# A change to a kernel

A Trainium2 kernel in Tile. Each change is traced through the code before it is run; then its result is given, and at the end why.

## The inputs

From the reference program:

~~~python
D_MODEL = 1024
BATCH = 1
SEQ = 512
DEPTH = 1
SB_HEADS = 16
SB_HEAD_DIM = 64
SB_WIDTH = SB_HEADS * SB_HEAD_DIM
RET_HEADS = 4
RET_QK_DIM = 256
RET_V_DIM = 2 * RET_QK_DIM
RET_QK_WIDTH = RET_HEADS * RET_QK_DIM
RET_V_WIDTH = RET_HEADS * RET_V_DIM
N_BRANCH = 2
BLOCK = 128
D_FF = -(-8 * D_MODEL // (3 * 256)) * 256
ROPE_BASE = 10000.0
EPS = 1e-6
N_MOD = 6
IN_SPLITS = (SB_WIDTH, 2 * SB_WIDTH, 3 * SB_WIDTH,
             3 * SB_WIDTH + RET_QK_WIDTH,
             3 * SB_WIDTH + 2 * RET_QK_WIDTH,
             3 * SB_WIDTH + 2 * RET_QK_WIDTH + RET_V_WIDTH,
             3 * SB_WIDTH + 2 * RET_QK_WIDTH + 2 * RET_V_WIDTH)
IN_WIDTH = 3 * SB_WIDTH + 2 * RET_QK_WIDTH + 2 * RET_V_WIDTH + N_BRANCH * D_MODEL
CHUNK = 64
D_MIX = D_MODEL
A_HEADS = 8
A_HEAD_DIM = 64
A_WIDTH = A_HEADS * A_HEAD_DIM
IDX_HEADS = 8
IDX_DIM = 32
TOPK_MAX = 256
B_HEADS = 4
B_KEY_DIM = 64
B_VAL_DIM = 128
B_WIDTH = B_HEADS * B_VAL_DIM
B_KEY_WIDTH = B_HEADS * B_KEY_DIM
def setup_inputs(seed=0):
    out = dict(first_inputs(seed))
    for name, value in second_inputs(seed + 1).items():
        if name != "x":
            out[name + "_2"] = value
    return out
def setup_inputs(seed=0):
    import zlib
    import numpy as np
    out = dict(_drawn_inputs(seed))
    spreads = {}
    factors = {'g_norm1': 2.819,
     'b_branch': 8.0,
     'g_norm2': 2.822,
     'b_gate_2': 8.0,
     'gla_norm_2': 6.794,
     'rel_bias_2': 3.732,
     'norm_ffn_2': 3.945,
     'norm_final_2': 2.834}
    for name, (base, spread) in spreads.items():
        noise = np.random.default_rng([zlib.crc32(name.encode()), seed]).standard_normal(out[name].shape)
        drawn = base * np.exp(spread * noise) if base else spread * noise
        out[name] = jnp.asarray(drawn.astype(out[name].dtype))
    for name, factor in factors.items():
        out[name] = (out[name] * factor).astype(out[name].dtype)
    return out
~~~

## The kernel

This version passes the check below. Parts that the changes do not touch are left out, as marked.

~~~python
from collections import deque
from contextlib import ExitStack, nullcontext
import numpy as np
import concourse.bass as bass
import concourse.tile as tile
from concourse import mybir
F32 = mybir.dt.float32
F32R = mybir.dt.float32r
BF16 = mybir.dt.bfloat16
U8 = mybir.dt.uint8
AF = mybir.ActivationFunctionType
ALU = mybir.AluOpType
PSUM = bass.MemoryType.PSUM
DRAM = bass.MemoryType.DRAM
T = 512
D = 1024
KD = D // 128
FF = 2816
KF = FF // 128
EPS = 1e-6
NEG = -1e30
C_COS, C_SIN, C_DEC, C_RST, C_ONEHOT = 0, 512, 1024, 3072, 3584
C_EYE, C_CHUNK, C_GLA = 3968, 4096, 4224
C_W = 4736
def constants():
    c = np.zeros((128, C_W), np.float32)
    p = np.arange(128)
    t = np.arange(T)
    inv = np.float32(10000.0) ** (-np.arange(0, 256, 2, dtype=np.float32) / np.float32(256))
    ang = inv[:, None] * t.astype(np.float32)[None, :]
    c[:, C_COS:C_COS + T] = np.cos(ang)
    c[:, C_SIN:C_SIN + T] = np.sin(ang)
    dist = t[None, :] - p[:, None]
    for h in range(4):
        lg = np.log(1.0 - 2.0 ** (-5.0 - h))
        c[:, C_DEC + h * T:C_DEC + (h + 1) * T] = np.where(dist >= 0, np.exp(np.maximum(dist, 0) * lg), 0.0) / 16.0
    c[:, C_RST:C_RST + T] = (t % 64 != 0)[None, :]
    i = np.arange(384)
    rel = np.where(i < 256, i - 128, i - 512)
    n = np.abs(rel)
    nf = np.maximum(n, 1).astype(np.float32)
    large = 8 + (np.log(nf / np.float32(8)) / np.float32(np.log(16.0)) * np.float32(8)).astype(np.int32)
    bucket = np.where(rel > 0, 16, 0) + np.where(n < 8, n, np.minimum(large, 15))
    c[0:32, C_ONEHOT:C_ONEHOT + 384] = bucket[None, :] == np.arange(32)[:, None]
    c[:, C_EYE:C_EYE + 128] = np.eye(128)
    c[:, C_CHUNK:C_CHUNK + 128] = np.where(p[None, :] // 64 <= p[:, None] // 64, 0.0, -NEG)
    blk = (p[:, None] // 64 == p[None, :] // 64) & (p[:, None] <= p[None, :])
    c[:, C_GLA:C_GLA + T] = np.tile(blk, (1, 4))
    return c
VECS = [("c", 8), ("b_ada", 48), ("g_norm1", 8), ("b_branch", 16), ("g_norm2", 8), ("g_final", 8),
        ("norm_mix_2", 8), ("gla_norm_2", 4), ("norm_ffn_2", 8), ("b_gate_2", 2)]
VOFF = {}
_o = 0
for _n, _k in VECS:
    VOFF[_n] = _o
    _o += _k
NVEC = _o
SLOTS = {"p": 32, "q": 36, "t": 12, "k": 3, "raw": 3, "wh": 3, "wl": 3}
STEP = 0.65
SB_FILL = (1.14, 1.12, 0.46)
T_FILL = (1.8, 2.35, 0.74)
G_FILL = 2.6
D_FILL = (1.2, 0.65, 0.84)
X_EARLY = 4
N_DIRECT = 2
class Feed:
    def __init__(self):
        self.q = deque()
        self.debt = 0.0
    def add(self, key, gen):
        self.q.append((key, gen))
    def step(self):
        key, gen = self.q[0]
        try:
            self.debt -= next(gen)
        except StopIteration:
            self.q.popleft()
    def fill(self, us):
        self.debt += us
        while self.debt > 0 and self.q:
            self.step()
        if not self.q:
            self.debt = 0.0
    def has(self, key):
        return any(k == key for k, _ in self.q)
    def need(self, key):
        while self.has(key):
            self.step()
        self.debt = max(self.debt, 0.0)
    def drain(self):
        while self.q:
            self.step()
        self.debt = 0.0
def run(gen):
    for _ in gen:
        pass
def build(tc, A, dump=None):
    nc = tc.nc
    with ExitStack() as es:
        P = es.enter_context(tc.tile_pool(name="sb", bufs=1))
        PS = es.enter_context(tc.tile_pool(name="ps", bufs=1, space=PSUM))
        DR = es.enter_context(tc.tile_pool(name="dr", bufs=1, space=DRAM))
        def new(tag, dt=F32):
            return P.tile([128, T], dt, tag=tag, name=tag, bufs=SLOTS[tag])
        def psum(tag):
            n = {"g": 3, "z": 2, "r": 2, "o": 1}[tag]
            return PS.tile([128, T], F32, tag=tag, name="ps_" + tag, bufs=n)
        def wtile(tag, shape, dt):
            return P.tile(shape, dt, tag=tag, name=tag, bufs=SLOTS[tag])
        def small(name, w, dt=F32, bufs=1):
            return P.tile([128, w], dt, tag=name, name=name, bufs=bufs)
        def f(x):
            return x.bitcast(F32)
        def show(name, tiles):
            if dump is not None:
                dump(nc, name, tiles)
        def split(src, hi, lo):
            nc.scalar.copy(hi, src)
            nc.vector.tensor_sub(lo, src, f(hi))
        def split_new(src, tag):
            hi = new(tag, F32R)
            lo = new(tag, F32R)
            split(src, hi, lo)
            return hi, lo
        def mm3(ps, lh, ll, rh, rl, start, stop):
            nc.tensor.matmul(ps, lh, rh, start=start, stop=False)
            nc.tensor.matmul(ps, lh, rl, start=False, stop=False)
            nc.tensor.matmul(ps, ll, rh, start=False, stop=stop)
        low_engine = {"e": nc.vector}
        def weights(w, k0, kn, c0, ncol):
            raw = wtile("raw", [128, kn, ncol], F32)
            nc.sync.dma_start(raw, w[k0 * 128:(k0 + kn) * 128, c0:c0 + ncol].rearrange("(k p) n -> p k n", p=128))
            wh = wtile("wh", [128, kn, ncol], F32R)
            wl = wtile("wl", [128, kn, ncol], F32R)
            nc.scalar.copy(wh, raw)
            low_engine["e"].tensor_tensor(out=wl, in0=raw, in1=f(wh), op=ALU.subtract)
            return wh, wl
        def ksteps(kt, step):
            return [(b, min(step, kt - b)) for b in range(0, kt, step)]
        def gemm(w, kt, c0, X, evac, n0=0, k0w=0, tag="g"):
            ps = [psum(tag) for _ in range(2)]
            for b, kn in ksteps(kt, 4):
                wh, wl = weights(w, k0w + b, kn, c0, 256)
                for n, i in ((n, i) for i in range(kn) for n in range(2)) if kt == 4 else \
                        ((n, i) for n in range(2) for i in range(kn)):
                    s, k = slice(n * 128, n * 128 + 128), b + i
                    mm3(ps[n], wh[:, i, s], wl[:, i, s], X[k][0], X[k][1], b + i == 0, b + i == kt - 1)
                    if b + i == kt - 1:
                        evac(n0 + n, ps[n])
                    yield STEP
        def gemm_tok(w, c0, X, evac):
            ps = [psum("g") for _ in range(2)]
            for k0 in (0, 4):
                wh, wl = weights(w, k0, 4, c0, 256)
                for t in range(4):
                    o = ps[t // 2][:, (t % 2) * 256:(t % 2) * 256 + 256]
                    ts = slice(t * 128, t * 128 + 128)
                    for i in range(4):
                        k = k0 + i
                        xh, xl = X[k]
                        nc.tensor.matmul(o, xh[:, ts], wh[:, i], start=k == 0 and t % 2 == 0, stop=False)
                        nc.tensor.matmul(o, xh[:, ts], wl[:, i], start=False, stop=False)
                        nc.tensor.matmul(o, xl[:, ts], wh[:, i], start=False, stop=k == KD - 1 and t % 2 == 1)
                        if k == KD - 1 and t % 2 == 1:
                            for u in (t - 1, t):
                                evac(u, ps[u // 2][:, (u % 2) * 256:(u % 2) * 256 + 256])
                        yield STEP / 2
        HS = (slice(0, 256), slice(256, 512))
        def gemm_halves(w, kt, c0, ncol, X, evac, mid=None, n0=0):
            step = 1024 // ncol
            nt = ncol // 128
            ws = [weights(w, b, kn, c0, ncol) for b, kn in ksteps(kt, step)]
            for hf in range(2):
                ps = [psum("gz"[hf]) for _ in range(nt)]
                for j, (b, kn) in enumerate(ksteps(kt, step)):
                    wh, wl = ws[j]
                    for n in range(nt):
                        s = slice(n * 128, n * 128 + 128)
                        for i in range(kn):
                            k = b + i
                            mm3(ps[n][:, 0:256], wh[:, i, s], wl[:, i, s], X[k][0][:, HS[hf]], X[k][1][:, HS[hf]],
                                k == 0, k == kt - 1)
                        if k == kt - 1:
                            evac(n0 + n, hf, ps[n][:, 0:256])
                if mid is not None:
                    mid(hf)
        def const(name, off, w, rows=128, eng=None):
            t = new("k")[:, 0:w] if name is None else small(name, w)
            (eng or nc.gpsimd).dma_start(t[0:rows], A["consts"][0:rows, off:off + w])
            return t
        warm = small("warm", 1)
        nc.vector.memset(warm, 0.0)
        nc.scalar.activation(warm, warm, AF.Sigmoid)
        eye = const("eye", C_EYE, 128, eng=nc.scalar)
        vrows = [new("k")[:, 0:128] for _ in range(2)]
        for i, (n, k) in enumerate(VECS):
            o = VOFF[n] - (0 if i < 3 else 64)
            nc.scalar.dma_start(vrows[i > 2][o:o + k], A[n].rearrange("(k p) -> k p", p=128))
        ones = small("ones", 1)
        nc.vector.memset(ones, 1.0)
        half = small("half", 16)
        nc.vector.memset(half, -0.5)
        def rsqrt_cols(out, src, n, scale):
            t = small("ms", 16, bufs=2)
            nc.vector.tensor_scalar(t[:, :n], src, scale, EPS, op0=ALU.mult, op1=ALU.add)
            nc.gpsimd.tensor_tensor(out=out, in0=t[:, :n], in1=half[:, :n], op=ALU.pow)
        def spread(ps, col, c0=0, n=4):
            for t in range(n):
                nc.tensor.matmul(ps[:, t * 128:t * 128 + 128], col[:, c0 + t:c0 + t + 1].to_broadcast([128, 128]), eye,
                                 start=True, stop=True)
        def colsum(ps, c0, srcs, n=4):
            for t in range(n):
                for i, s in enumerate(srcs):
                    nc.tensor.matmul(ps[:, c0 + t:c0 + t + 1], s[:, t * 128:t * 128 + 128], ones[:, 0:1],
                                     start=i == 0, stop=i == len(srcs) - 1)
        w_ada4 = A["w_ada"].rearrange("(k p) (g n) -> p k g n", p=128, n=D)
        def ada_load(k, k0):
            tag = "raw" if k0 == 0 or k % 2 == 0 else "q" if k == 1 else "wl"
            n = 2 if tag == "q" else 4
            rows = []
            for j in range(k0, k0 + 4, n):
                raw = (new(tag) if n == 2 else wtile(tag, [128, 1024], F32)).rearrange("p (k n) -> p k n", n=256)
                for g in range(2):
                    nc.sync.dma_start(raw[:, :, g * 128:g * 128 + 128], w_ada4[:, j:j + n, g, k * 128:(k + 1) * 128])
                rows += [raw[:, i] for i in range(n)]
            return rows
        xr = []
        first = ada_load(0, 0)
        for t in range(4):
            xt = wtile("wh" if t < 3 else "wl", [128, D], F32)
            nc.sync.dma_start(xt, A["x"][t * 128:(t + 1) * 128])
            xr.append(xt)
        cols = small("cols", NVEC)
        def vec_cols(b):
            n = (64, NVEC - 64)[b]
            ps = psum("o")
            nc.tensor.transpose(ps[:, 0:n], vrows[b][0:n], eye[0:n, 0:n])
            nc.vector.tensor_copy(cols[:, 64 * b:64 * b + n], ps[:, 0:n])
        vec_cols(0)
        def col(n, i):
            return cols[:, VOFF[n] + i:VOFF[n] + i + 1]
        cact = small("cact", 8)
        nc.scalar.activation(cact, cols[:, 0:8], AF.Sigmoid)
        nc.vector.tensor_mul(cact, cact, cols[:, 0:8])
        bsc1 = small("bsc1", 8)
        nc.vector.tensor_scalar(bsc1, cols[:, VOFF["b_ada"] + 8:VOFF["b_ada"] + 16], 1.0, None, op0=ALU.add)
        w_in = A["w_in"]
        mod = small("mod", 48)
        def ada_part(raws, acc):
            for k in range(KD):
                w, c = raws[k], cact[:, k:k + 1]
                if k == 0:
                    nc.vector.tensor_scalar(acc, w, c, None, op0=ALU.mult)
                else:
                    nc.vector.scalar_tensor_tensor(out=acc, in0=w, scalar=c, in1=acc, op0=ALU.mult, op1=ALU.add)
        def ada_total(acc):
            ps = psum("o")
            for i in range(2):
                nc.tensor.matmul(ps[:, i:i + 1], acc[:, i * 128:i * 128 + 128], ones[:, 0:1], start=True, stop=True)
            return ps
        def arrive(k):
            raws = (first if k == 0 else ada_load(k, 0)) + ada_load(k, 4)
            wr = [new("q"), new("q")]
            nc.sync.dma_start(wr[0], w_in[k * 128:(k + 1) * 128, 0:512])
            last = nc.sync.dma_start(wr[1][:, 0:256], w_in[k * 128:(k + 1) * 128, 1024:1280])
            acc = new("t")[:, 0:256]
            ada_part(raws, acc)
            return acc, wr, last
        coming = [arrive(0)]
        xT = []
        def x_turn(k):
            ps = psum("rrgggzzr"[k])
            for t in range(4):
                nc.tensor.transpose(ps[:, t * 128:t * 128 + 128], xr[t][:, k * 128:k * 128 + 128], eye)
            xk = new("p")
            nc.scalar.copy(xk, ps)
            xT.append(xk)
        for k in range(X_EARLY):
            x_turn(k)
        ss = small("ss", 4)
        for t in range(4):
            junk = wtile("wl", [128, D], F32)
            if t % 2 == 0:
                nc.scalar.activation(junk, xr[t], AF.Square, accum_out=ss[:, t:t + 1])
            else:
                nc.vector.tensor_tensor_reduce(out=junk, in0=xr[t], in1=xr[t], op0=ALU.mult, op1=ALU.add, scale=1.0,
                                               scalar=0.0, accum_out=ss[:, t:t + 1])
        rx = small("rx", 4)
        rsqrt_cols(rx, ss, 4, 1.0 / D)
        R0 = new("t")
        rps = psum("r")
        spread(rps, rx)
        nc.scalar.copy(R0, rps)
        for k in range(X_EARLY, KD):
            x_turn(k)
        pending = []
        def ada_finish():
            while pending:
                c, acc = pending.pop()
                ps = ada_total(acc)
                nc.vector.tensor_add(mod[:, c:c + 2], ps[:, 0:2], cols[:, VOFF["b_ada"] + c:VOFF["b_ada"] + c + 2])
        def ada_pair(c):
            raws = []
            for k0 in (0, 4):
                raw = wtile("raw", [128, 4, 256], F32)
                nc.sync.dma_start(raw, A["w_ada"][k0 * 128:k0 * 128 + 512, c * 128:c * 128 + 256]
                                  .rearrange("(k p) n -> p k n", p=128))
                raws += [raw[:, i] for i in range(4)]
            acc = small("adaacc", 256, bufs=2)
            ada_part(raws, acc)
            ada_finish()
            pending.append((c, acc))
        ada_left = list(range(16, 48, 2))
        def ada_next():
            if ada_left:
                ada_pair(ada_left.pop(0))
            else:
                ada_finish()
        def norm_mod(x, R, a, shift, out, sl=slice(0, T)):
            t = new("t")[:, sl]
            nc.vector.scalar_tensor_tensor(out=t, in0=x[:, sl], scalar=a, in1=R, op0=ALU.mult, op1=ALU.mult)
            hi, lo = out[0][:, sl], out[1][:, sl]
            if shift is None:
                split(t, hi, lo)
            else:
                nc.scalar.activation(hi, t, AF.Identity, bias=shift)
                nc.vector.scalar_tensor_tensor(out=lo, in0=t, scalar=shift, in1=f(hi), op0=ALU.add, op1=ALU.subtract)
        def pair(tag):
            return new(tag, F32R), new(tag, F32R)
        H = []
        a1 = small("a1", 8)
        acc = [psum("g") for _ in range(3)] + [psum("z") for _ in range(2)] + [psum("r")]
        def modulated(k):
            ps = ada_total(coming[k][0])
            nc.vector.tensor_add(mod[:, k:k + 1], ps[:, 0:1], col("b_ada", k))
            nc.vector.scalar_tensor_tensor(out=a1[:, k:k + 1], in0=ps[:, 1:2], scalar=bsc1[:, k:k + 1],
                                           in1=col("g_norm1", k), op0=ALU.add, op1=ALU.mult)
            H.append(pair("p"))
            if k < N_DIRECT:
                norm_mod(xT[k], R0, a1[:, k:k + 1], mod[:, k:k + 1], H[k])
                return
            t = new("t")
            nc.scalar.activation(t, xn[k], AF.Identity, scale=a1[:, k:k + 1], bias=mod[:, k:k + 1])
            split(t, *H[k])
        xn = {}
        ws = {}
        def w_split(k):
            wr = coming[k][1]
            wh = wtile("wh", [128, 1024], F32R)
            wl = wtile("wl", [128, 1024], F32R)
            for r, o, n in ((wr[0], 0, 512), (wr[1], 512, 256)):
                nc.scalar.copy(wh[:, o:o + n], r[:, 0:n])
                nc.gpsimd.tensor_tensor(out=wl[:, o:o + n], in0=r[:, 0:n], in1=f(wh[:, o:o + n]), op=ALU.subtract)
            ws[k] = wh, wl
        def x_norm(k):
            if k >= N_DIRECT:
                xn[k] = new("p")
                nc.gpsimd.tensor_tensor(out=xn[k], in0=xT[k], in1=R0, op=ALU.mult)
        x_norm(0)
        w_split(0)
        modulated(0)
        x_norm(1)
        coming.append(arrive(1))
        for k in range(KD):
            if k + 2 < KD:
                coming.append(arrive(k + 2))
                x_norm(k + 2)
            if k + 1 < KD:
                w_split(k + 1)
                modulated(k + 1)
            wh, wl = ws[k]
            for n, off in enumerate((0, 128, 512, 640, 256, 384)):
                s = slice(off, off + 128)
                mm3(acc[n], wh[:, s], wl[:, s], H[k][0], H[k][1], k == 0, k == KD - 1)
        last_load = coming[-1][2]
        vec_cols(1)
        show("hT", H)
        xspill = DR.tile([KD, 128, T], F32, name="xspill")
        with tc.issue_after(last_load.ins):
            for k in range(KD):
                nc.sync.dma_start(xspill[k], xT[k])
        def q_stack(ps, out, scale=1.0):
            for e in range(2):
                hr, lr = slice(64 * e, 64 * e + 64), slice(64 - 64 * e, 128 - 64 * e)
                t = new("q", F32R)
                nc.scalar.activation(t[hr], ps[hr], AF.Copy, scale=scale)
                nc.vector.scalar_tensor_tensor(out=t[lr], in0=ps[hr], scalar=scale, in1=f(t[hr]), op0=ALU.mult,
                                               op1=ALU.subtract)
                out.append(t)
        def k_stack(ps, out):
            lo = new("q", F32R)
            for e in range(2):
                hr, lr = slice(64 * e, 64 * e + 64), slice(64 - 64 * e, 128 - 64 * e)
                t = new("q", F32R)
                nc.scalar.copy(t[hr], ps[hr])
                nc.scalar.copy(t[lr], ps[hr])
                nc.vector.tensor_sub(lo[hr], ps[hr], f(t[hr]))
                out.append((t, lo))
        def scores(z, W, ts, qs, ks, h):
            r = slice(64 * (h % 2), 64 * (h % 2) + 64)
            nc.tensor.matmul(z[:, 0:W], qs[h][:, ts], ks[h][0][:, 0:W], start=True, stop=False)
            nc.tensor.matmul(z[:, 0:W], qs[h][r, ts], ks[h][1][r, 0:W], start=False, stop=True)
        def v_stack(tag):
            dst = [new(tag, F32R).rearrange("p (h d) -> p h d", d=128) for _ in range(4)]
            def ev(t, ps):
                p4 = ps.rearrange("p (h d) -> p h d", d=64)
                nc.scalar.copy(dst[t][:, :, 0:64], p4)
                nc.vector.tensor_sub(dst[t][:, :, 64:128], p4, f(dst[t][:, :, 0:64]))
            return dst, ev
        def turn(blocks, rhs, out):
            for j in range(4):
                W = (4 - j) * 128
                tp = psum("r")
                for i in range(j, 4):
                    o, src = tp[:, (i - j) * 128:(i - j) * 128 + 128], blocks[i][:, j * 128:j * 128 + 128]
                    if rhs is None:
                        nc.tensor.transpose(o, src, eye)
                    else:
                        nc.tensor.matmul(o, src, rhs[:, i * 128:i * 128 + 128], start=True, stop=True)
                ah, al = new("t", F32R), new("t", F32R)
                split(tp[:, 0:W], ah[:, 0:W], al[:, 0:W])
                out.append((ah, al))
                yield
        pairbuf = {}
        def weigh(at, vs, h, tag):
            o = psum("o")
            for j in range(4):
                W = (4 - j) * 128
                for p in ((0, 1) if j == 0 else (1, 0)):
                    w = 128 if p == 0 else 64
                    nc.tensor.matmul(o[0:w, j * 128:T], vs[j][:, h % 4, 0:w], at[j][p][:, 0:W],
                                     start=j == 0 and p == 0, stop=j == 3 and p == 0)
            if h % 2 == 0:
                pairbuf["s"] = new("t")
            s = pairbuf["s"]
            low = new("t")
            nc.scalar.copy(low[0:64], o[64:128])
            nc.vector.tensor_add(s[64 * (h % 2):64 * (h % 2) + 64], o[0:64], low[0:64])
            return split_new(s, tag) if h % 2 else None
        bg = Feed()
        low_engine["e"] = nc.vector
        qs, ks, vs = [], [], {}
        def ev_q(n, ps):
            q_stack(ps, qs)
        def ev_k(n, ps):
            k_stack(ps, ks)
        for n in (0, 1):
            ev_q(n, acc[n])
            ev_k(n, acc[2 + n])
        for n in (4, 5):
            ev_q(n, acc[n])
        for g in range(4):
            if g > 1:
                bg.add("qk%d" % g, gemm(w_in, KD, 256 * g, H, ev_q))
            if g > 0:
                bg.add("qk%d" % g, gemm(w_in, KD, 1024 + 256 * g, H, ev_k))
            def later(g=g):
                vs[g], ev = v_stack("q")
                yield from gemm_tok(w_in, 2048 + 256 * g, H, ev)
            bg.add("v%d" % g, later())
        def gates(c0, boff, tag, out):
            def ev(n, ps):
                out[n] = new(tag)
                nc.scalar.activation(out[n], ps, AF.Sigmoid, bias=col("b_branch", boff + n))
            for c in range(4):
                yield from gemm(w_in, KD, c0 + 256 * c, H, ev, n0=2 * c)
        gsb = {}
        bg.add("gsb", gates(9216, 0, "q", gsb))
        def sb_weights(h, out):
            for i in range(4):
                W = (i + 1) * 128
                ts = slice(i * 128, W)
                z = psum("z")
                scores(z, W, ts, qs, ks, h)
                nb = new("t")
                nc.scalar.activation(nb[:, 0:W], z[:, 0:W], AF.Sigmoid, scale=-0.125)
                a = new("q")
                nc.scalar.activation(a[:, 0:W], z[:, 0:W], AF.Sigmoid, scale=0.125)
                for x, fill in ((nb, 1.0), (a, 0.0)):
                    nc.gpsimd.affine_select(out=x[:, ts], in_=x[:, ts], pattern=[[-1, 128]], compare_op=ALU.is_gt,
                                            fill=fill, base=0, channel_multiplier=1)
                pr = new("t")
                nc.vector.tensor_tensor_scan(pr[:, 0:W - 1][:, ::-1], nb[:, 1:W][:, ::-1], nb[:, 1:W][:, ::-1], 1.0,
                                             op0=ALU.mult, op1=ALU.min)
                nc.vector.tensor_mul(a[:, 0:W - 1], a[:, 0:W - 1], pr[:, 0:W - 1])
                out.append(a)
                yield
        osb = []
        prev = None
        for h in range(17):
            cur = None
            if h < 16:
                bg.need("qk%d" % (h // 4))
                cur = []
                for _ in sb_weights(h, cur):
                    bg.fill(SB_FILL[0])
            if h > 0:
                at = []
                for _ in turn(prev, None, at):
                    bg.fill(SB_FILL[1])
                bg.need("v%d" % ((h - 1) // 4))
                bg.fill(SB_FILL[2])
                r = weigh(at, vs[(h - 1) // 4], h - 1, "p")
                if r is not None:
                    osb.append(r)
            prev = cur
        bg.drain()
        low_engine["e"] = nc.vector
        show("osb", osb)
        m1spill = DR.tile([KD, 128, T], F32, name="m1spill")
        def ev_sb(n, ps):
            m = new("t")
            nc.vector.tensor_mul(m, ps, gsb[n])
            nc.gpsimd.dma_start(m1spill[n], m)
        for c in range(4):
            run(gemm(A["w_proj_sb"], KD, 256 * c, osb, ev_sb, n0=2 * c))
        with tc.issue_after(last_load.ins):
            cos = const(None, C_COS, 512, eng=nc.sync)
            sin = const(None, C_SIN, 512, eng=nc.sync)
        P2 = {}
        def rotary(d):
            hold = {}
            def ev(n, ps):
                hold[n] = ps
                if n == 0:
                    return
                p1, p2 = hold[0], hold[1]
                a, b, c, e = new("t"), new("t"), new("t"), new("t")
                nc.vector.tensor_mul(a, p1, cos)
                nc.vector.tensor_mul(c, p1, sin)
                nc.vector.tensor_mul(b, p2, sin)
                nc.vector.tensor_mul(e, p2, cos)
                nc.gpsimd.tensor_tensor(out=a, in0=a, in1=b, op=ALU.subtract)
                nc.gpsimd.tensor_tensor(out=c, in0=c, in1=e, op=ALU.add)
                d[0] = split_new(a, "q")
                d[1] = split_new(c, "q")
            return ev
        def proj_ret(h, orr, last=None):
            for c in range(4):
                wh, wl = weights(A["w_proj_ret"], 4 * h, 4, 256 * c, 256)
                for m in range(2):
                    n = 2 * c + m
                    s = slice(m * 128, m * 128 + 128)
                    ps = psum("g")
                    for k in range(4):
                        mm3(ps, wh[:, k, s], wl[:, k, s], orr[k][0], orr[k][1], k == 0, k == 3)
                    if last is not None:
                        last(n, ps)
                    elif h == 0:
                        P2[n] = new("p")
                        nc.scalar.copy(P2[n], ps)
                    else:
                        nc.vector.tensor_add(P2[n], ps, P2[n])
        def ret_qk(h):
            rq, rk = {}, {}
            run(gemm(w_in, KD, 3072 + 256 * h, H, rotary(rq)))
            ada_next()
            run(gemm(w_in, KD, 4096 + 256 * h, H, rotary(rk)))
            return rq, rk
        rq, rk = ret_qk(0)
        for h in range(4):
            dec = const(None, C_DEC + h * T, T)
            vv = []
            for c in range(2):
                vt = [pair("p") for _ in range(2)]
                def ev_v(t, ps):
                    s = slice((t % 2) * 256, (t % 2) * 256 + 256)
                    split(ps, vt[t // 2][0][:, s], vt[t // 2][1][:, s])
                run(gemm_tok(w_in, 5120 + 512 * h + 256 * c, H, ev_v))
                vv.append(vt)
                if c == 0:
                    ada_next()
            sg = {}
            def ev_g(n, ps):
                s = new("t")
                nc.scalar.activation(s, ps, AF.Sigmoid)
                sg[n] = new("q")
                nc.vector.tensor_mul(sg[n], ps, s)
            sc = []
            for c in range(2):
                run(gemm(w_in, KD, 7168 + 512 * h + 256 * c, H, ev_g, n0=2 * c))
                if c == 0:
                    ada_next()
                    for j in range(4):
                        W = (4 - j) * 128
                        js = slice(j * 128, j * 128 + 128)
                        z = psum("z")
                        for n in range(2):
                            mm3(z[:, 0:W], rk[n][0][:, js], rk[n][1][:, js], rq[n][0][:, j * 128:T], rq[n][1][:, j * 128:T],
                                n == 0, n == 1)
                        s = new("t")
                        nc.vector.tensor_mul(s[:, 0:W], z[:, 0:W], dec[:, 0:W])
                        sh, sl = pair("q")
                        split(s[:, 0:W], sh[:, 0:W], sl[:, 0:W])
                        sc.append((sh, sl))
            of = []
            sq = None
            for e in range(4):
                o = psum("r")
                for j in range(4):
                    W = (4 - j) * 128
                    vh, vl = vv[e // 2][j // 2]
# ... lines 603 to 614 left out
            def ret_norm():
# ... lines 616 to 621 left out
                R = psum("o")
# ... lines 623 to 644 left out
        def ev_merge(n, ps):
            m1 = new("q")
            nc.sync.dma_start(m1, m1spill[n])
            nc.vector.tensor_add(P2[n], ps, P2[n])
            nc.vector.tensor_mul(P2[n], P2[n], gret[n])
            nc.vector.tensor_add(P2[n], P2[n], m1)
            merged[n] = split_new(P2[n], "q")
# ... lines 652 to 654 left out
        def joint(w, kt, X, x, gate, nstat, finish):
            part = [None] * len(nstat)
            tails = [[[] for _ in nstat] for _ in range(2)]
            def upd(n, ps, sl):
                if gate is None:
                    nc.vector.tensor_add(x[n][:, sl], ps, x[n][:, sl])
                else:
                    nc.vector.scalar_tensor_tensor(out=x[n][:, sl], in0=ps, scalar=mod[:, gate + n:gate + n + 1],
                                                   in1=x[n][:, sl], op0=ALU.mult, op1=ALU.add)
            def ev(n, ps):
                upd(n, ps, slice(0, T))
                for i, g in enumerate(nstat):
                    s = new("t")
                    nc.scalar.activation(s, x[n], AF.Square, scale=1.0 if g is None else col(g, n))
                    if part[i] is not None:
                        nc.gpsimd.tensor_tensor(out=s, in0=s, in1=part[i], op=ALU.add)
                    part[i] = s
            def ev_half(n, hf, ps):
                upd(n, ps, HS[hf])
                for i, g in enumerate(nstat):
                    s = new("t")[:, 0:256]
                    nc.scalar.activation(s, x[n][:, HS[hf]], AF.Square, scale=1.0 if g is None else col(g, n))
                    tails[hf][i].append(s)
            def mid(hf):
                st = psum("o")
                for i in range(len(nstat)):
                    colsum(st, 2 * i, [part[i][:, HS[hf]]] + tails[hf][i], 2)
                finish(hf, st)
# ... lines 683 to 688 left out
                def ev6(n, ps):
                    if n == 0:
                        ev(6, ps)
                run(gemm1(w, kt, 768, X, ev6))
                gemm_halves(w, kt, 896, 128, X, ev_half, mid, n0=7)
        def gemm1(w, kt, c0, X, evac):
            ps = psum("g")
            for b, kn in ksteps(kt, 8):
                wh, wl = weights(w, b, kn, c0, 128)
                for i in range(kn):
                    mm3(ps, wh[:, i], wl[:, i], X[b + i][0], X[b + i][1], b + i == 0, b + i == kt - 1)
                yield STEP * kn
            evac(0, ps)
        def rstd(st, c0, out, oc):
            rsqrt_cols(out[:, oc:oc + 2], st[:, c0:c0 + 2], 2, 1.0 / D)
# ... lines 704 to 712 left out
        def fin2(hf, st):
            rc = small("rc", 16, bufs=2)
            rstd(st, 0, rc, 0)
            R = psum("r")
            spread(R, rc, 0, 2)
            for k in range(KD):
                norm_mod(x2[k], R[:, 0:256], a2[:, k:k + 1], mod[:, 24 + k:25 + k], H2[k], HS[hf])
        joint(A["w_out"], KD, merged, x2, 16, [None], fin2)
        show("x2", x2)
        def ffn_hidden(w_a, ca, w_u, cu, X):
            hid = []
            for c in range(11):
                act = {}
                def ev_a(n, ps, sl=slice(0, T)):
                    s = new("t")
                    if n not in act:
                        act[n] = new("t")
                    nc.scalar.activation(s[:, sl], ps, AF.Sigmoid)
                    nc.vector.tensor_mul(act[n][:, sl], ps, s[:, sl])
                def ev_u(n, ps):
                    nc.vector.tensor_mul(act[n], ps, act[n])
                    i = len(hid)
                    hid.append(split_new(act[n], "p" if i < 4 else "q"))
# ... lines 736 to 746 left out
        yspill = DR.tile([KD, 128, T], F32, name="yspill")
        R1 = new("k")
        def fin3(hf, st):
# ... lines 750 to 757 left out
            R = psum("r")
# ... lines 759 to 769 left out
        def ev_qi(n, hf, ps):
            for e in range(4):
                h = 4 * n + e
                if qi[h] is None:
                    qi[h] = new("q", F32R)
                t, r = qi[h], slice(32 * e, 32 * e + 32)
                nc.scalar.copy(t[0:32, HS[hf]], ps[r])
                nc.scalar.copy(t[32:64, HS[hf]], ps[r])
                nc.vector.tensor_sub(t[64:96, HS[hf]], ps[r], f(t[0:32, HS[hf]]))
        gemm_halves(w2, KD, 1536, 256, H3, ev_qi)
        wps = psum("g")
        for k0 in (0, 4):
            raw = wtile("raw", [128, 4, 56], F32)
            nc.sync.dma_start(raw[:, :, 0:40], w2[k0 * 128:k0 * 128 + 512, 1792:1832]
                              .rearrange("(k p) n -> p k n", p=128))
            nc.sync.dma_start(raw[:, :, 40:56], w2[k0 * 128:k0 * 128 + 512, 2856:2872]
                              .rearrange("(k p) n -> p k n", p=128))
            wh = wtile("wh", [128, 4, 96], F32R)
            wl = wtile("wl", [128, 4, 96], F32R)
            nc.gpsimd.memset(f(wh), 0.0)
            nc.gpsimd.memset(f(wl), 0.0)
            split(raw[:, :, 0:40], wh[:, :, 0:40], wl[:, :, 0:40])
            split(raw[:, :, 40:56], wh[:, :, 64:80], wl[:, :, 64:80])
            for i in range(4):
                k = k0 + i
# ... lines 795 to 808 left out
        def index_scores(i):
            W = (i + 1) * 128
            ts = slice(i * 128, W)
            scr = new("q")
            masks[i] = scr
            for h in range(8):
                z = psum("zr"[h % 2])
                nc.tensor.matmul(z[:, 0:W], qi[h][0:96, ts], ki[0:96, 0:W], start=True, stop=True)
                d = new("t")
                nc.scalar.activation(d[:, 0:W], z[:, 0:W], AF.Relu)
# ... lines 819 to 824 left out
                yield 0.65
            nc.vector.tensor_sub(scr[:, ts], scr[:, ts], chunk)
        def topk_rounds(i, n):
            W = (i + 1) * 128
            scr = masks[i]
            for _ in range(n):
                m8 = small("m8", 8, bufs=2)
                tc.keep_in_program_order(nc.vector.max(out=m8, in_=scr[:, 0:W]))
                nc.vector.match_replace(out=scr[:, 0:W], in_to_replace=m8, in_values=scr[:, 0:W], imm_value=-3e38)
        def topk_end(i):
            W = (i + 1) * 128
            ts = slice(i * 128, W)
            scr = masks[i]
            nc.vector.tensor_scalar(scr[:, 0:W], scr[:, 0:W], -2e38, -NEG, op0=ALU.is_gt, op1=ALU.mult)
            nc.vector.tensor_add(scr[:, ts], scr[:, ts], chunk)
        def topk_steps():
            for _ in index_scores(3):
# ... lines 842 to 865 left out
        def ev_og(n, ps):
            s = new("t")
            nc.scalar.activation(s, ps, AF.Sigmoid)
            og[n] = new("q")
            nc.vector.scalar_tensor_tensor(out=og[n], in0=ps, scalar=col("gla_norm_2", n), in1=s, op0=ALU.mult,
                                           op1=ALU.mult)
        def plain(d):
            def ev(n, ps):
                d[n] = new("q")
                nc.scalar.copy(d[n], ps)
            return ev
        vb = []
        def vb_gemm(c):
            if c == 0:
                vb.extend(new("p") for _ in range(4))
            def ev(t, ps):
                nc.scalar.copy(vb[t][:, c * 256:c * 256 + 256], ps)
            yield from gemm_tok(w2, 2344 + 256 * c, H3, ev)
        def gla_gates(out):
# ... lines 885 to 888 left out
            for n in range(2):
                g = psum("o")
                nc.tensor.matmul(g, wgu[64:80, n * 128:n * 128 + 128], wig[64:80], start=True, stop=True)
                bg_ = col("b_gate_2", n)
                ab.append(new("t"))
# ... lines 894 to 927 left out
        def gla_turn(n):
            if n == 0:
                gl["kdT"] = [new("p"), new("p")]
            tp = psum("o")
            for t in range(4):
                nc.tensor.transpose(tp[:, t * 128:t * 128 + 128], kb[n][:, t * 128:t * 128 + 128], eye)
            for t in range(2):
                nc.vector.tensor_copy(gl["kdT"][t].rearrange("p (t c) -> p t c", t=2)[:, :, n * 128:n * 128 + 128],
                                      tp[:, t * 256:t * 256 + 256].rearrange("p (t c) -> p t c", t=2))
        def gla_state(n, c):
# ... lines 938 to 941 left out
            kv = psum("r")
            r = slice(64 * (c % 2), 64 * (c % 2) + 64)
            k0 = ((c // 2) % 2) * 256 + n * 128
            nc.tensor.matmul(kv[:, 0:256], kdT[c // 4][r, k0:k0 + 128], vb[c // 2][r, n * 256:n * 256 + 256],
                             start=True, stop=True)
            dst = st_n[c // 4][:, (c % 4) * 128:(c % 4) * 128 + 128]
            for hh in range(2):
                rr = slice(64 * hh, 64 * hh + 64)
                if c == 0:
                    nc.vector.tensor_copy(dst[rr], kv[rr, hh * 128:hh * 128 + 128])
# ... lines 952 to 955 left out
        def gla_inner(h):
            n, rr = h // 2, slice(64 * (h % 2), 64 * (h % 2) + 64)
            z = psum("r")
            for b in range(4):
                bs = slice(b * 128, b * 128 + 128)
                nc.tensor.matmul(z[:, bs], gl["k", n][rr, bs], qb[n][rr, bs], start=True, stop=True)
            at = new("q")
            nc.gpsimd.memset(at, 0.0)
            nc.vector.copy_predicated(at, gl["mask"], z)
            gl["at", h] = at
        def gla_out(h):
            n, rr = h // 2, slice(64 * (h % 2), 64 * (h % 2) + 64)
            at = gl["at", h]
            o = psum("r")
            for b in range(4):
                bs = slice(b * 128, b * 128 + 128)
                nc.tensor.matmul(o[:, bs], vb[b][:, h * 128:h * 128 + 128], at[:, bs], start=True, stop=False)
                for c in (2 * b, 2 * b + 1):
                    if c == 0:
                        continue
                    s = gl["S", n][(c - 1) // 4][rr, ((c - 1) % 4) * 128:((c - 1) % 4) * 128 + 128]
                    nc.tensor.matmul(o[:, c * 64:c * 64 + 64], s, qb[n][rr, c * 64:c * 64 + 64], start=False,
                                     stop=c == 2 * b + 1)
            oh = new("q")
# ... lines 980 to 989 left out
        def gla_norm(h):
            R = psum("o")
            spread(R, gl["r", h])
            oh = gl["o", h]
            nc.vector.tensor_mul(oh, oh, R)
            nc.gpsimd.tensor_tensor(out=oh, in0=oh, in1=og[h], op=ALU.mult)
            cat[4 + h] = split_new(oh, "q")
# ... lines 997 to 1027 left out
        gps = psum("o")
        nc.tensor.matmul(gps[0:8, 0:384], rel[0:32], onehot[0:32], start=True, stop=True)
        grow = new("t")[:, 0:384]
        nc.vector.tensor_scalar(grow[0:8], gps[0:8, 0:384], -1.0, None, op0=ALU.mult)
        gd = DR.tile([8, 384], F32, name="gd")
# ... lines 1033 to 1035 left out
        gt = DR.tile([8, 129, 384], F32, name="gt")
        nc.gpsimd.dma_start(gt, bass.AP(tensor=gd.tensor, offset=gd.offset, ap=[[384, 8], [0, 129], [1, 384]]))
        qa, ka, va = [], [], {}
        def va_gemm(c):
            va[c], ev = v_stack("p")
            yield from gemm_tok(w2, 1024 + 256 * c, H3, ev)
        def ev_qa(n, ps):
            q_stack(ps, qa, -0.125)
        def ev_ka(n, ps):
            k_stack(ps, ka)
# ... lines 1046 to 1056 left out
        def residual():
            for k in range(KD):
                xk = new("p")
                nc.sync.dma_start(xk, yspill[k])
                nc.vector.scalar_tensor_tensor(out=xk, in0=xk, scalar=col("g_final", k), in1=R1, op0=ALU.mult,
                                               op1=ALU.mult)
                x3.append(xk)
            def ev(n, ps):
                nc.vector.tensor_add(x3[n], ps, x3[n])
            late = [cat[4 + k] for k in range(4)]
            for c in range(4):
                yield from gemm(A["w_out_2"], 4, 256 * c, late, ev, n0=2 * c, k0w=4)
# ... lines 1069 to 1089 left out
        def dsa_weights(h, out, dgs):
            for i in range(4):
                W = (i + 1) * 128
                ts = slice(i * 128, W)
                mb = new("p")
                near = min(W, 256)
# ... lines 1096 to 1099 left out
                z = psum("z")
                scores(z, W, ts, qa, ka, h)
                st = small("smx", 4, bufs=4)
                mn, sm, rs = (st[:, c:c + 1] for c in range(3))
# ... lines 1104 to 1106 left out
                nc.vector.reciprocal(rs, sm)
                nc.scalar.activation(dgs[:, ts], eye, AF.Copy, scale=rs)
                out.append(mb)
                yield
# ... lines 1111 to 1131 left out
        def fin4(hf, st):
            rc = small("rc", 16, bufs=2)
            rstd(st, 0, rc, 0)
            R = psum("r")
            spread(R, rc, 0, 2)
            for k in range(KD):
                norm_mod(x3[k], R[:, 0:256], col("norm_ffn_2", k), None, H4[k], HS[hf])
# ... lines 1139 to 1147 left out
        for b in range(2):
            ps = [psum("g"), psum("g"), psum("g"), psum("o")] if b == 0 else \
                [psum("z"), psum("z"), psum("r"), psum("r")]
            for t in range(4):
                for k in range(4):
                    nc.tensor.matmul(ps[t][:, k * 128:k * 128 + 128], x3[4 * b + k][:, t * 128:t * 128 + 128], eye,
                                     start=k == 0, stop=False)
            held = []
            def products(t, k0, kn, wh, wl):
                ts = slice(t * 128, t * 128 + 128)
                for i in range(kn):
                    k = k0 + i
                    xh, xl = hid[k]
                    nc.tensor.matmul(ps[t], xh[:, ts], wh[:, i], start=False, stop=False)
                    nc.tensor.matmul(ps[t], xh[:, ts], wl[:, i], start=False, stop=False)
                    nc.tensor.matmul(ps[t], xl[:, ts], wh[:, i], start=False, stop=k == KF - 1)
            for k0, kn in ksteps(KF, 2):
                wh, wl = weights(A["w_ffn_down_2"], k0, kn, b * 512, 512)
# ... lines 1166 to 1190 left out
NAMES = ["x", "c", "w_ada", "b_ada", "g_norm1", "w_in", "b_branch", "w_proj_sb", "w_proj_ret", "w_out", "g_norm2",
         "w_ffn_in", "w_ffn_out", "g_final", "norm_mix_2", "w_in_2", "w_gate_up_2", "b_gate_2", "gla_norm_2",
         "w_out_2", "rel_bias_2", "norm_ffn_2", "w_ffn_gate_2", "w_ffn_up_2", "w_ffn_down_2", "norm_final_2"]
def layout(inputs):
    arrays = {}
    for n in NAMES:
        a = np.asarray(inputs[n])
        if n not in ("rel_bias_2", "g_final", "norm_final_2"):
            a = a[0]
        arrays["in_" + n] = np.ascontiguousarray(a)
    arrays["in_consts"] = constants()
    return arrays
def kernel(**inputs):
    import concourse.bacc as bacc
    from concourse.bass_utils import run_bass_kernel_spmd
    arrays = layout(inputs)
    nc = bacc.Bacc("TRN2", target_bir_lowering=False, num_devices=1)
    A = {n[3:]: nc.dram_tensor(n, a.shape, F32, kind="ExternalInput").ap() for n, a in arrays.items()}
    A["out"] = nc.dram_tensor("out", (T, D), F32, kind="ExternalOutput").ap()
    with tile.TileContext(nc) as tc:
        build(tc, A)
    r = run_bass_kernel_spmd(nc, [arrays], core_ids=[0])
    return r.results[0]["out"][None]
~~~

## The check

Each version is built for the chip and then run in the instruction-level simulator with its race detector on. The run must end, and the outputs must be finite and agree with the reference within bounds. A version can fail by a data race, a semaphore race, a deadlock, NaN or inf, wrong values, a read of memory that it has not written, or a refusal by the build. The simulator fills memory that was never written with NaN and refuses most reads of bytes that still belong to an earlier tile. Tile gives a tile its slot at its first write; tiles of one tag take their slots in the order in which the code first writes them, while other ready work may be reordered; a deadlock over slots is found when the kernel is built. The race detector takes semaphore waits and drains, with what follows from them, as order. Queue order serves between TensorE's matmuls and transposes, except in the row-tile case below; on another engine it does not order a compute instruction's write after an earlier compute instruction's read, whatever the distance. It also counts as data races, when nothing orders them, two engines on one PSUM bank and 32-partition quadrant, reads included; two matmuls from different row tiles of one tiling mode into one bank and quadrant; and two Pool instructions in which different Q7 cores both read or both write the same 16 partitions, the cores being counted from each operand's start partition. A wait on an engine's compute instruction covers its earlier compute instructions. Most reads of SBUF or PSUM bytes last written under another tensor's name are refused, padding included.

## Change 1, to the kernel above

~~~diff
--- before.py
+++ after.py
@@ -55,7 +55,7 @@
     VOFF[_n] = _o
     _o += _k
 NVEC = _o
-SLOTS = {"p": 32, "q": 36, "t": 12, "k": 3, "raw": 3, "wh": 3, "wl": 3}
+SLOTS = {"p": 32, "q": 28, "t": 12, "k": 3, "raw": 5, "wh": 2, "wl": 2}
 STEP = 0.65
 SB_FILL = (1.14, 1.12, 0.46)
 T_FILL = (1.8, 2.35, 0.74)
~~~

### Trace

1. The diff has one hunk, the `SLOTS` line. "q" goes from 36 to 28 slots of [128, 512] fp32, 2 KiB per partition each. "raw" goes from 3 to 5 slots of 4 KiB. "wh" and "wl" each go from 3 to 2 slots of 4 KiB. "p", "t" and "k" stay. No shape, index, PSUM tag or engine changes. Every user of these tags through `new` and `wtile` is touched.

2. Space: q gives back 8 × 2 = 16 KiB, wh and wl give back 4 KiB each, and raw takes 2 × 4 = 8 KiB. The net is 16 KiB less per partition, so the "no space" suspicion closes.

3. "raw", first trips: `ada_load(0, 0)` takes one tile of 4 × 256 fp32, and `arrive(0)` takes another through `ada_load(0, 4)`. More slots only relax the waits on this tag, and the order of first writes stays the same. Nothing arises here.

4. "wh", first users in code order: `xt = wtile("wh" if t < 3 else "wl", [128, D], F32)` for t = 0..3, each first written by `nc.sync.dma_start(xt, A["x"][...])`.
   - t = 0 takes wh slot 0.
   - t = 1 takes wh slot 1.
   - t = 2 needs a third wh slot. The count is now 2, so it must wait until xr[0] or xr[1] is released.
   - t = 3 takes wl slot 0.

5. Can xr[0] or xr[1] be released before xr[2] is written? A release depends on all accessors of the tile. Those of xr[0] are the transposes in `x_turn(k)` for k = 0..7, `nc.tensor.transpose(ps[:, t * 128:...], xr[t][:, k * 128:...], eye)`, and the `AF.Square` pass. Those of xr[1] are the same eight turns and `tensor_tensor_reduce`. So x_turn(7) must have read both.

6. Could reordering run all t = 0 and t = 1 transposes ahead of every t = 2 one? The PSUM tags decide it. `psum("rrgggzzr"[k])` gives tag r to turns 0, 1 and 7, and `rps = psum("r")` stands between them. Tag r has 2 slots.
   - Turn 0 takes r slot 0 and turn 1 takes r slot 1.
   - rps is the third r tile. It needs turn 0's or turn 1's bank released, which needs `nc.scalar.copy(xk, ps)` over all 512 columns, and so the t = 2 transpose of xr[2].
   - x_turn(7) takes the fourth r tile, first written after rps.
   
   rps also depends on data from xr[2]: `spread(rps, rx)` reads rx, made from `ss`, whose column 2 comes from xr[2].

7. The cycle is therefore: the DMA into xr[2] waits for the release of xr[0] or xr[1]; that release waits for x_turn(7); x_turn(7) waits for an r bank behind rps and turns 0 and 1; those need xr[2]. All of these lines are printed. No schedule breaks it, because tiles of one tag are first written in code order. This is a deadlock over slots, found when the kernel is built.

8. "wl": xr[3] takes one slot. The junk tiles `junk = wtile("wl", [128, D], F32)` rotate through the other, each released after its single write. Two slots suffice here. `arrive(1)` loads k = 1 with tag "q" for k0 = 0 and with "wl" for `ada_load(1, 4)`? The tag expression with k0 = 4, k = 1 gives "q" for both halves; "wl" is used for k = 3, 5, 7 with k0 = 4. Those come after the xr uses. No separate certain fault is shown here.

9. "wh" and "wl" in `gemm_halves`: `ws = [weights(...) for b, kn in ksteps(kt, step)]` holds all weights across both halves. For `gemm_halves(w2, KD, 1536, 256, H3, ev_qi)` step is 4, giving 2 pairs, which fit. For `gemm_halves(w, kt, 896, 128, ...)` step is 8. With kt = 8 that is 1 pair. With kt = 22 it would be 3 pairs, but the branch and the FFN call are partly left out (joint), so this is not relied on.

10. "q" later: `hid.append(split_new(act[n], "p" if i < 4 else "q"))` runs over 11 × 2 = 22 entries. Entries 4..21 are 18 pairs, 36 q tiles, exactly the old count. In the last FFN, `products` reads `hid[k]` for every k in each of `for b in range(2)`, so all 36 stay live until b = 1. With 28 slots the 29th tile, the first of pair 18, finds none free. Part of ffn_hidden is left out, but the appended tags are printed, and this too is a deadlock over slots.

11. Ranking: the wh cycle of steps 4 to 7 is met first and is certain on every schedule. The q shortage of step 10 lies behind it and is of the same kind. No race, stale read or wrong value can come before it, since slot waits stop the build. The forecast is that the build reports a deadlock, at the load of the third x tile.

Verdict before the run: it deadlocks (chance of passing: 1 in 100).

### Result

The version deadlocked.

~~~text
DeadlockException: Deadlock detected!
Tile wh_91 (needed by I-92, InstDMACopy from kernel.py::231) is waiting for a slot of tag 'wh' (without tag= or offset=, a tile's tag is its name) of pool 'sb' (bufs=2); all of that tag's slots are held by wh_87, wh_89.
Tile raw_358 (needed by I-359, InstDMACopy from kernel.py::224) is waiting for a slot of tag 'raw' (without tag= or offset=, a tile's tag is its name) of pool 'sb' (bufs=5); all of that tag's slots are held by raw_221, raw_243, raw_246, raw_299, raw_355.
Tile k_3884 (needed by I-3885, InstDMACopy from kernel.py::189) is waiting for a slot of tag 'k' (without tag= or offset=, a tile's tag is its name) of pool 'sb' (bufs=3); all of that tag's slots are held by k_3707, k_3709, k_69.
If the tiles on a line above must be live at the same time, raise bufs= for their tag or give some of them another tag.
  line 1210, in kernel: with tile.TileContext(nc) as tc:
~~~

## Trying a fix

Steps 4 to 7 found it: wh_91 is xr[2], its two slots held by wh_87 and wh_89, xr[0] and xr[1]. Step 10's 36 q tiles stay short. Step 9's `gemm_halves` likely takes three pairs; the final `held` may too. Raw's two extra slots can carry the third pair.

~~~diff
--- before.py
+++ after.py
@@ -56,5 +56,5 @@
     _o += _k
 NVEC = _o
-SLOTS = {"p": 32, "q": 28, "t": 12, "k": 3, "raw": 5, "wh": 2, "wl": 2}
+SLOTS = {"p": 32, "q": 36, "t": 12, "k": 3, "raw": 5, "wh": 2, "wl": 2}
 STEP = 0.65
 SB_FILL = (1.14, 1.12, 0.46)
@@ -128,9 +128,9 @@
             nc.tensor.matmul(ps, ll, rh, start=False, stop=stop)
         low_engine = {"e": nc.vector}
-        def weights(w, k0, kn, c0, ncol):
+        def weights(w, k0, kn, c0, ncol, tags=("wh", "wl")):
             raw = wtile("raw", [128, kn, ncol], F32)
             nc.sync.dma_start(raw, w[k0 * 128:(k0 + kn) * 128, c0:c0 + ncol].rearrange("(k p) n -> p k n", p=128))
-            wh = wtile("wh", [128, kn, ncol], F32R)
-            wl = wtile("wl", [128, kn, ncol], F32R)
+            wh = wtile(tags[0], [128, kn, ncol], F32R)
+            wl = wtile(tags[1], [128, kn, ncol], F32R)
             nc.scalar.copy(wh, raw)
             low_engine["e"].tensor_tensor(out=wl, in0=raw, in1=f(wh), op=ALU.subtract)
@@ -170,5 +170,6 @@
             step = 1024 // ncol
             nt = ncol // 128
-            ws = [weights(w, b, kn, c0, ncol) for b, kn in ksteps(kt, step)]
+            ws = [weights(w, b, kn, c0, ncol, ("wh", "wl") if b < 2 * step else ("raw", "raw"))
+                  for b, kn in ksteps(kt, step)]
             for hf in range(2):
                 ps = [psum("gz"[hf]) for _ in range(nt)]
@@ -228,5 +229,5 @@
         first = ada_load(0, 0)
         for t in range(4):
-            xt = wtile("wh" if t < 3 else "wl", [128, D], F32)
+            xt = wtile(("wh", "wh", "raw", "wl")[t], [128, D], F32)
             nc.sync.dma_start(xt, A["x"][t * 128:(t + 1) * 128])
             xr.append(xt)
@@ -1163,5 +1164,6 @@
                     nc.tensor.matmul(ps[t], xl[:, ts], wh[:, i], start=False, stop=k == KF - 1)
             for k0, kn in ksteps(KF, 2):
-                wh, wl = weights(A["w_ffn_down_2"], k0, kn, b * 512, 512)
+                wh, wl = weights(A["w_ffn_down_2"], k0, kn, b * 512, 512,
+                                 ("raw", "raw") if k0 % 6 == 4 else ("wh", "wl"))
                 if k0 < KF - 6:
                     for t in range(4):
~~~

xr[2] now takes a raw slot, so no x tile waits for x_turn(7). A third weight pair takes two raw slots and leaves three for loads, as before the change. Slot space is 202 KiB per partition, equal to the kernel that passed: nine 4 KiB slots and 36 q slots. The risk is a left-out line that holds three wh or wl tiles some other way; a pass is likelier than not. Chance of passing: 77 in 100.

The patched version passed the check.

The run confirms that moving xr[2] to "raw" breaks the wait of the third x load; the patched version was not run on a chip. The patch cures the fault and keeps raw 5, wh 2 and wl 2, but gives up the whole "q" cut and with it the net saving of 16 KiB. Restoring "q" and moving the third weight pairs were not tested alone, and the need for those pairs was guessed partly at left-out lines.

## Why change 1 failed

Tiles of one tag get slots in code order at their first write, as the section on the check says. So a tag needs a slot for each tile that must be live together. Before the change three "wh" slots held all three x tiles there. The "raw" and "k" lines likely follow: `R0 = new("t")` is never written, so later `acc` tiles cannot start and `vec_cols(1)` is stuck.

On a chip. The build stops while the instructions are being ordered, so no program exists and nothing reaches a chip.

The trace in hindsight. Steps 4 to 7 decided it: the message confirms the wait of step 4 and its two holders, and the cycle of steps 5 to 7 follows from the printed code. Step 8 is false in "with tag "q" for k0 = 0": `ada_load` gives "raw" when `k0 == 0`; for k = 1 only k0 = 4 gives "q". Step 10's "the first of pair 18" holds only if 18 is the index in `hid`: 28 slots hold 14 pairs, so the 29th tile opens the 15th "q" pair, `hid` entry 18. Its count of 18 pairs and 36 tiles is right. That shortage was not run by itself, and the patched version has 36 "q" slots, so step 10 stays open. So does step 9: the patched version gives a third pair "raw" slots, and no run tested it without them.

To carry over. When a change lowers a tag's slot count, check, for each tile of that tag that finds all slots held, that the last use of some holder can finish before this tile's first write. Follow the data and the slot waits of other tags on the way (here PSUM "r"); if no holder can be freed first, the build deadlocks.
